# A change to a kernel

A Trainium2 kernel in raw Bass. Each change is traced through the code before it is run; then its result is given, and at the end why.

## The inputs

From the reference program:

~~~python
D_MODEL = 1024
BATCH = 1
SEQ = 512
DEPTH = 1
PLE_DIM = 256
ATTN_HEADS = 8
ATTN_HEAD_DIM = 64
ATTN_WIDTH = ATTN_HEADS * ATTN_HEAD_DIM
Q_BLOCK = 128
CONV_WIDTH = ATTN_WIDTH
CONV_K = 3
N_BRANCH = 2
PEER_HEADS = 8
PEER_NKEYS = 128
PEER_N_EXPERTS = PEER_NKEYS * PEER_NKEYS
PEER_QDIM = 256
PEER_HALF = PEER_QDIM // 2
PEER_TOPK = 16
TOKEN_CHUNK = 128
EPS = 1e-6
IN_SIZES = [ATTN_WIDTH, ATTN_WIDTH, ATTN_WIDTH, ATTN_HEADS,
            CONV_WIDTH, CONV_WIDTH, CONV_WIDTH, D_MODEL, D_MODEL]
IN_TOTAL = sum(IN_SIZES)
IN_SPLITS = np.cumsum(IN_SIZES)[:-1].tolist()
kernel_name = "fox_shortconv_peer_hybrid"
_drawn_inputs = setup_inputs
def setup_inputs(seed: int = 0) -> dict:
    key = jax.random.key(seed)
    ks = jax.random.split(key, 20)
    D = D_MODEL
    f32 = jnp.float32
    nrm = lambda k, shape, s: jax.random.normal(k, shape, f32) * s
    return {
        "x": nrm(ks[0], (BATCH, SEQ, D), 1.0),
        "p": nrm(ks[1], (DEPTH, BATCH, SEQ, PLE_DIM), 1.0),
        "g_mix": 1.0 + nrm(ks[2], (DEPTH, D), 0.02),
        "w_in": nrm(ks[3], (DEPTH, D, IN_TOTAL), D ** -0.5),
        "b_f": jax.random.uniform(ks[4], (DEPTH, ATTN_HEADS), f32, 1.0, 6.0),
        "conv_w": nrm(ks[5], (DEPTH, CONV_K, CONV_WIDTH), CONV_K ** -0.5),
        "w_branch": nrm(ks[6], (DEPTH, N_BRANCH, ATTN_WIDTH, D), ATTN_WIDTH ** -0.5),
        "w_out": nrm(ks[7], (DEPTH, D, D), D ** -0.5),
        "g_ffn": 1.0 + nrm(ks[8], (DEPTH, D), 0.02),
        "w_peer_q": nrm(ks[9], (DEPTH, D, PEER_HEADS, PEER_QDIM), D ** -0.5),
        "peer_k1": nrm(ks[10], (DEPTH, PEER_HEADS, PEER_NKEYS, PEER_HALF), PEER_HALF ** -0.5),
        "peer_k2": nrm(ks[11], (DEPTH, PEER_HEADS, PEER_NKEYS, PEER_HALF), PEER_HALF ** -0.5),
        "peer_u": nrm(ks[12], (DEPTH, PEER_N_EXPERTS, D), D ** -0.5),
        "peer_v": nrm(ks[13], (DEPTH, PEER_N_EXPERTS, D), PEER_HEADS ** -0.5),
        "g_ple": 1.0 + nrm(ks[14], (DEPTH, D), 0.02),
        "w_ple_gate": nrm(ks[15], (DEPTH, D, D), D ** -0.5),
        "w_ple_proj": nrm(ks[16], (DEPTH, PLE_DIM, D), PLE_DIM ** -0.5),
        "g_final": 1.0 + nrm(ks[17], (D,), 0.02),
    }
def setup_inputs(seed=0):
    import zlib
    import numpy as np
    out = dict(_drawn_inputs(seed))
    spreads = {}
    factors = {'g_ple': 42.925, 'g_final': 8.249}
    for name, (base, spread) in spreads.items():
        noise = np.random.default_rng([zlib.crc32(name.encode()), seed]).standard_normal(out[name].shape)
        drawn = base * np.exp(spread * noise) if base else spread * noise
        out[name] = __import__('jax').numpy.asarray(drawn.astype(out[name].dtype))
    for name, factor in factors.items():
        out[name] = (out[name] * factor).astype(out[name].dtype)
    return out
~~~

## The kernel

This version passes the check below. Parts that the changes do not touch are left out, as marked.

~~~python
from contextlib import ExitStack
import concourse.bass as bass
from concourse import mybir
F32 = mybir.dt.float32
F32R = mybir.dt.float32r
BF16 = mybir.dt.bfloat16
U32 = mybir.dt.uint32
ALU = mybir.AluOpType
ACT = mybir.ActivationFunctionType
AX = mybir.AxisListType
P = 128
T = 512
# ... lines 13 to 21 left out
PH = 8
NK = 128
TOPK = 16
HK = PH * TOPK
# ... lines 26 to 34 left out
U_PQ = U_OUT + DC
N_PQ = 2 * PH
PLAIN_PQ = 3
U_DENSE = U_PQ + N_PQ
GB = 8
GROUPS = NK // GB
EARLY = GROUPS - 1
DENSE = T - P
IN_BUFS = 8
IN_LAG = 4
# ... lines 45 to 51 stand in the diff
TILE_ORDER = (1, 2, 3, 0)
BATCH = 16
BATCHES = HK // BATCH
ROWS = 8
ROW_LAG = 5
U_V0 = U_DENSE + NK
U_PLE = U_DENSE + 2 * NK
U_GATE = U_PLE + 3
N_UNITS = U_GATE + DC
END_ORDER = (1, 2, 0, 3)
RAW = 4
# ... lines 63 to 76 left out
ZERO = 1024
ZEROS = NK * DENSE // ZERO
# ... lines 79 to 83 left out
    return 26 + (i - 65) * 2 // 7 if i < 198 else 64 + (i - 198) * 4 // 13
def picks_at(step):
    return [k for k in range(HK) if (k // 2 if k < BATCH else BATCH // 2 + (k - BATCH) * 7 // 8) == step]
def rows_at(step):
    return [k for k in range(HK) if BATCH // 2 + k * 7 // 8 == step]
def batch_at(step):
    return [b for b in range(BATCHES) if BATCH // 2 + 3 + BATCH * 7 // 8 * b == step]
def low_by_dve(n):
# ... lines 92 to 104 stand in the diff
    return U_DENSE + PAIR_U <= n < U_DENSE + PAIR_END
def pair_of(n):
    return (n - U_DENSE - PAIR_U) // 2
def highs_before(n):
    return sum(not paired(k) for k in range(n))
def kept_before(u):
    return sum(not paired(U_DENSE + k) for k in range(u))
def peer_block_kernel(nc, xT, pT, stream, w_f, b_f, conv_w, gains, keysT, gate_dram, gelu_dram, outT):
    ctx = ExitStack()
    with ctx:
        def sb(name, shape, dt, where=ctx):
            return where.enter_context(nc.sbuf_tensor(name, shape, dt))
# ... lines 117 to 121 left out
        tokens = ExitStack()
        hh = sb("hh", [P, DC, T], F32R, tokens)
        hl = sb("hl", [P, DC, T], F32R, tokens)
        tokens.close()
        rows = sb("rows", [P, ROWS, D], F32)
        raw = sb("raw", [P, RAW, UW], F32)
# ... lines 128 to 135 left out
        iota_k = sb("iota_k", [P, TOPK], BF16)
# ... lines 137 to 179 left out
        score_at = sb("score_at", [P, HK], U32)
        row_at = sb("row_at", [P, HK], U32)
        pick_g = sb("pick_g", [P, HK], F32)
        picked = sb("picked", [P, HK], F32)
        pick_w = sb("pick_w", [P, HK], F32)
# ... lines 185 to 190 left out
        gate_at = sb("gate_at", [P, TT - 1, HK], U32)
        gate_val = sb("gate_val", [P, TT - 1, HK], F32)
# ... lines 193 to 197 left out
        v12 = sb("v12", [P, TT, N_PQ, TOPK], F32, rt)
        i12 = sb("i12", [P, TT, N_PQ, TOPK], U32, rt)
        gsum = sb("gsum", [P, 2, PH], F32, rt)
        plain = ExitStack()
        xh = sb("xh", [P, DC, T], F32R, plain)
        xl = sb("xl", [P, DC, T], F32R, plain)
        plain.close()
        rs = ExitStack()
        cand = sb("cand", [P, PH, TOPK, TOPK], F32, rs)
        i12b = sb("i12b", [P, N_PQ, TOPK], BF16, rs)
# ... lines 208 to 214 stand in the diff
        earlier = sb("earlier", [P, HK], F32, rs)
        rs.close()
        rt.close()
        quarters = ExitStack()
        th = sb("th", [P, 4, KHALF, THALF], F32R, quarters)
        tl = sb("tl", [P, 4, KHALF, THALF], F32R, quarters)
        sums = sb("sums", [P, 4, KHALF * P], F32, quarters)
        product_one = sb("product_one", [P, 2, THALF], F32, quarters)
# ... lines 223 to 247 left out
        raw_in = [sem(f"raw_in{i}") for i in range(RAW)]
# ... lines 249 to 295 left out
        chosen_ready = sem("chosen_ready")
        zero_set = sem("zero_set")
        zero_out = sem("zero_out")
# ... lines 299 to 303 left out
        t_ready = sem("t_ready")
        th_done = sem("th_done")
        tl_done = sem("tl_done")
        sums_ready = sem("sums_ready")
        pair_hi = sem("pair_hi")
        pair_lo = sem("pair_lo")
# ... lines 310 to 353 left out
        dve_own = sem("dve_own")
# ... lines 355 to 364 left out
        def wait_low(eng, n):
            if paired(n):
                eng.wait_ge(pair_lo, 4 * pair_of(n) + 2)
            elif low_by_dve(n):
# ... lines 369 to 372 left out
        def _(sp):
            def load_x(i):
                sp.dma_start(x[:, 2 * i:2 * i + 2, :], xT[2 * i:2 * i + 2].rearrange("c p t -> p c t")).then_inc(x_in[i], 16)
            def load_block(b):
                if b >= IN_BUFS:
                    sp.wait_ge(w_done, b - IN_BUFS + 1)
                elif b == 0:
                    sp.wait_ge(unit_used, U_DENSE + PAIR_END)
                    for r in range(TT - 1):
                        sp.wait_ge(scattered[r], 16 * HK)
                sp.wait_ge(score_kept[b % 4], 16 * (b // 4 + 1))
                sp.dma_start(score_in[:, b % IN_BUFS, :], score_dram[b, :, P:]).then_inc(score_back[b % IN_BUFS], 16)
                sp.dma_start(gate[:, b % IN_BUFS, :], gates[:, b, :]).then_inc(gate_in[b % IN_BUFS], 16)
            gates_flat = gates.rearrange("b a t -> b (a t)")
            def clear_gates(i):
                if i == 0:
                    sp.wait_ge(zero_set, 1)
                sp.dma_start(gates_flat[:, ZERO * i:ZERO * (i + 1)], zeros[:]).then_inc(zero_out, 16)
            for n in range(N_UNITS):
                m = n - U_V0
                for i in {0: (0,), 1: (1,), 2: (2, 3)}.get(n, ()):
                    load_x(i)
                for i in range(ZEROS):
                    if U_PQ + 9 + i // 2 == n:
                        clear_gates(i)
                if 0 <= m - IN_LAG < NK:
                    load_block(m - IN_LAG)
                if n >= RAW:
                    wait_low(sp, n - RAW)
                if n == U_PLE:
                    sp.dma_start(raw[:, n % RAW, :].rearrange("p (k t) -> p k t", k=2), pT).then_inc(raw_in[n % RAW], 16)
                elif U_PLE < n < U_GATE:
                    sp.dma_start(raw[:, n % RAW, :], stream[U_PLE + 5 * (n - U_PLE - 1)]).then_inc(raw_in[n % RAW], 16)
                elif n >= U_GATE:
                    half, kk = divmod(n - U_GATE, 4)
                    first = U_PLE + 5 * half + 1
                    part = stream[first:first + 4, :, 2 * P * kk:2 * P * (kk + 1)]
                    sp.dma_start(raw[:, n % RAW, :].rearrange("p (j w) -> p j w", j=4),
                                 part.rearrange("j p w -> p j w")).then_inc(raw_in[n % RAW], 16)
                else:
                    sp.dma_start(raw[:, n % RAW, :], stream[n]).then_inc(raw_in[n % RAW], 16)
            for i, tile in enumerate(END_ORDER):
                for half in range(2):
                    k = 2 * i + half
                    sp.wait_ge(out_ready, k + 1)
                    sp.dma_start(outT[4 * half:4 * (half + 1), :, tile * P:(tile + 1) * P].rearrange("c p t -> p c t"),
                                 outb[:, k % 4, :].rearrange("p (c t) -> p c t", c=4)).then_inc(stored[k % 4], 16)
            for i in range(4):
                sp.wait_ge(stored[i], 32)
        @block.gpsimd
        def _(pool):
# ... lines 424 to 438 left out
            nc.gpsimd.iota(iota_k[:], pattern=[[1, TOPK]], base=0, channel_multiplier=0,
# ... lines 440 to 442 left out
            def low(n):
# ... lines 444 to 446 left out
                nc.gpsimd.tensor_tensor(wl[:, n % SL, :], raw[:, n % RAW, :], wh[:, n % SL, :].bitcast(F32),
                                        ALU.subtract).then_inc(lo_done, 1)
            gate_list = gates.rearrange("b a t -> (b a t)").unsqueeze(1)
            def scatter(i):
                r, h = HEAD_ORDER[i // TOPK]
                if i == 0:
                    pool.wait_ge(zero_out, 16 * ZEROS)
                if i % TOPK == 0:
                    pool.wait_ge(gates_ready, PH * r + h + 1)
                    if h > 0:
                        pool.wait_ge(scattered[r], 16 * TOPK * h)
                if i == 0 or pace(i) > pace(i - 1):
                    pool.wait_ge(unit_used, U_DENSE + pace(i))
                k = TOPK * h + i % TOPK
# ... lines 461 to 466 left out
            for n in range(U_PQ + SL - 1, U_DENSE + SL):
# ... lines 468 to 494 left out
        def _(pe):
# ... lines 496 to 541 left out
            for j in range(4):
# ... lines 543 to 550 left out
                values(j, hh, wl, False, True).then_inc(unit_used, 1)
# ... lines 552 to 681 left out
            def score_chunk(u, c, which):
                if c == 0 and which == 0:
                    if u < 2:
                        pe.wait_ge(pq_out, N_PQ)
                    elif u >= PAIR_END and u < PAIR_END + 2:
                        pe.wait_ge(part_added, 4 * (PAIR_N - 2 + u - PAIR_END) + 1)
                    else:
                        pe.wait_ge(early_done, kept_before(u - 1))
                    wait_low(pe, U_DENSE + u)
# ... lines 691 to 702 left out
            def quarter(p, block, bank, bh, bl, start, stop):
# ... lines 704 to 710 left out
            def tokens(k, j):
                at = (slice(None), slice(k * KHALF, (k + 1) * KHALF), slice(j * THALF, (j + 1) * THALF))
                return hh[at], hl[at]
            def product(p, block, bank, half, bh, bl):
                return quarter(p, block, psum[bank + p % 2][:, half * THALF:(half + 1) * THALF], bh, bl, True, True)
            def pair_products(p):
                pe.wait_ge(pair_lo, 4 * p + 1)
                if p < 2:
                    pe.wait_ge(early_done, kept_before(PAIR_U - 1 + p))
                else:
                    pe.wait_ge(part_kept, p - 1)
                product(p, A11, 6, 0, *tokens(0, 0)).then_inc(made, 1)
                if p >= 2:
                    pe.wait_ge(part_added, 4 * (p - 1))
                product(p, A12, 0, 0, *tokens(1, 0)).then_inc(made, 1)
                pe.wait_ge(pair_lo, 4 * p + 2)
                product(p, A22, 4, 1, th[:, T4], tl[:, T4]).then_inc(made, 1)
                pe.wait_ge(pair_lo, 4 * p + 3)
                product(p, S1, 2, 0, th[:, T1], tl[:, T1]).then_inc(made, 1)
                product(p, S2, 0, 1, th[:, T2], tl[:, T2]).then_inc(made, 1)
                pe.wait_ge(pair_lo, 4 * p + 4)
                product(p, S3, 2, 1, th[:, T3], tl[:, T3]).then_inc(made, 1)
                product(p, S4, 4, 0, *tokens(1, 1)).then_inc(unit_used, 2)
# ... lines 734 to 738 left out
            pe.wait_ge(th_done, 4)
            pe.wait_ge(tl_done, 4)
            for p in range(PAIR_N):
                pair_products(p)
            for u in range(PAIR_END, NK):
# ... lines 744 to 746 left out
                if u == NK - TAIL_U + 1:
                    pe.wait_ge(part_added, 4 * PAIR_N)
# ... lines 749 to 802 left out
            pe.wait_ge(row_added, HK)
# ... lines 804 to 856 left out
        def _(act):
# ... lines 858 to 860 left out
            def high(n):
                act.wait_ge(raw_in[n % RAW], 16 * (n // RAW + 1))
                nc.scalar.activation(wh[:, n % SL, :], raw[:, n % RAW, :], ACT.Copy).then_inc(hi_done, 1)
# ... lines 864 to 874 left out
            def normed_high(k, c):
                act.wait_ge(hf_ready, DC * k + c + 1)
                nc.scalar.activation(hh[:, c, :], psum[4 + c % 2], ACT.Copy).then_inc(hh_ready, 1)
# ... lines 878 to 995 left out
            for c in range(DC):
# ... lines 997 to 1001 left out
                nc.scalar.activation(hh[:, c, :], merged[:, c, :], ACT.Copy).then_inc(mh_ready, 1)
# ... lines 1003 to 1043 left out
            def scores_out(u):
                act.wait_ge(unit_used, U_DENSE + u + 1)
# ... lines 1046 to 1048 left out
                if u < PAIR_U - SL or u >= PAIR_END:
                    next_high(U_DENSE + u)
# ... lines 1051 to 1055 left out
            def pair_high(p, k):
                n = U_DENSE + PAIR_U + 2 * p
                base = 4 * (p % 2) * UW
                if k == 0:
                    act.wait_ge(unit_used, n - 4 if p == 0 else n - 2)
                    act.wait_ge(raw_in[n % RAW], 16 * (n // RAW + 1))
                    part, block = raw[:, n % RAW, :], A11
                elif k == 1:
                    act.wait_ge(raw_in[(n + 1) % RAW], 16 * ((n + 1) // RAW + 1))
                    part, block = raw[:, (n + 1) % RAW, KHALF * P:], A22
                else:
                    act.wait_ge(sums_ready, 2 * p + k - 1)
                    part, block = sums[:, 2 * (k - 2):2 * (k - 1), :].rearrange("p s w -> p (s w)"), S1 if k == 2 else S3
                at = base + block * KHALF * P
                width = KHALF * P if k == 1 else 2 * KHALF * P
                nc.scalar.activation(wh_flat[:, at:at + width], part, ACT.Copy).then_inc(pair_hi, 1)
# ... lines 1072 to 1076 left out
            def keep_pair(p):
                act.wait_ge(part_added, 4 * p + 4)
                keep(PAIR_U + 2 * p)
                keep(PAIR_U + 2 * p + 1)
            def high_of_next(p, k):
                if p + 1 < PAIR_N:
                    pair_high(p + 1, k)
                else:
                    act.wait_ge(unit_used, U_DENSE + PAIR_END - 2)
                    high(U_DENSE + PAIR_END + k)
            def pair_steps(p):
# ... lines 1088 to 1093 left out
                high_of_next(p, 3)
                if p == PAIR_N - 1:
                    act.wait_ge(unit_used, U_DENSE + PAIR_END)
                    high(U_DENSE + PAIR_END + 4)
                    high(U_DENSE + PAIR_END + 5)
                    keep_pair(p)
                    high(U_DENSE + PAIR_END + 6)
                    high(U_DENSE + PAIR_END + 7)
# ... lines 1102 to 1108 stand in the diff
            def gelu(b):
                if b >= NK:
                    return
                act.wait_ge(score_back[b % IN_BUFS], 16 * (b // IN_BUFS + 1))
                if b == LEAD:
                    act.wait_ge(early_done, kept_before(NK))
                elif 2 <= b < LEAD or b > LEAD + 1:
                    act.wait_ge(wsplit, b - 1)
# ... lines 1117 to 1122 left out
                    act.wait_ge(unit_used, U_V0 + b - RING + 1)
                nc.scalar.activation(act_h[:, b % RING, :], act_bank(b), ACT.Copy).then_inc(wcopy, 1)
            for u in range(NK):
                for r in range(TT):
                    if EXP_AT[r] == u:
                        act.wait_ge(top_ready, r + 1)
                        nc.scalar.activation(top[:], top[:], ACT.Exp).then_inc(gexp, 1)
                if not paired(U_DENSE + u):
# ... lines 1131 to 1142 stand in the diff
                    act.wait_ge(x_turned, 1)
                    nc.scalar.activation(sparse_sum[:], pairs[2][:], ACT.Copy).then_inc(sum_copied, 1)
                step = u - NK
                if step >= -LEAD:
                    high_act(step + LEAD)
                if -LEAD - 2 <= step < -2:
                    gelu(step + LEAD + 2)
            gelu(LEAD)
            gelu(LEAD + 1)
            for step in range(NK):
                high_act(step + LEAD)
                gelu(step + LEAD + 2)
                for batch in batch_at(step):
                    act.wait_ge(picks_in[batch], 16 * BATCH)
                    part = slice(BATCH * batch, BATCH * (batch + 1))
# ... lines 1158 to 1160 left out
            def std_of(tile):
                if tile == 0:
                    act.wait_ge(row_added, HK)
# ... lines 1164 to 1170 left out
            def high2(i):
                cols = slice(END_ORDER[i] * P, (END_ORDER[i] + 1) * P)
                for half in range(2):
                    act.wait_ge(hf2_ready, 2 * i + half + 1)
                    nc.scalar.activation(hh[:, 4 * half:4 * (half + 1), cols],
# ... lines 1176 to 1229 left out
        def _(dve):
            chain = [0]
            def mark(ins):
                chain[0] += 1
                ins.then_inc(dve_own, 1)
            def link(ins):
                mark(ins)
                dve.wait_ge(dve_own, chain[0])
            def add_square(k, c):
# ... lines 1239 to 1241 left out
                else:
                    dve.wait_ge(sq_used, DC * k + c)
                    nc.vector.tensor_tensor(rstd[:], psum[4 + c % 2], rstd[:], ALU.add).then_inc(sq_used, 1)
            def norm(k):
                dve.wait_ge(std_ready, k + 1)
                link(nc.vector.reciprocal(factor[:], factor[:]))
                for tt in range(TT):
                    nc.vector.tensor_scalar(rstd[:, tt * P:(tt + 1) * P], ident[:], factor[:, tt:tt + 1], None,
                                            ALU.mult).then_inc(diag_ready, 1)
                dve.wait_ge(row_ready, k + 1)
                for c in range(DC + 1):
                    if c < DC:
                        if c >= 2:
                            dve.wait_ge(h_ready, DC * k + c - 1)
                        nc.vector.scalar_tensor_tensor(out=psum[4 + c % 2], in0=x[:, c, :], scalar=gain[:, k, c:c + 1],
                                                       in1=psum[7][:], op0=ALU.mult, op1=ALU.mult).then_inc(hf_ready, 1)
                    if c >= 1:
                        dve.wait_ge(hf_ready, DC * k + c)
                        dve.wait_ge(hh_ready, DC * k + c)
                        nc.vector.tensor_tensor(hl[:, c - 1, :], psum[4 + (c - 1) % 2], hh[:, c - 1, :].bitcast(F32),
                                                ALU.subtract).then_inc(h_ready, 1)
            def plain_low(k, high_part, low_part, c):
                dve.wait_ge(xh_ready, DC * k + c + 1)
                nc.vector.scalar_tensor_tensor(out=low_part[:, c, :], in0=x[:, c, :], scalar=gain[:, k, c:c + 1],
                                               in1=high_part[:, c, :].bitcast(F32), op0=ALU.mult,
                                               op1=ALU.subtract).then_inc(xl_ready, 1)
# ... lines 1268 to 1278 left out
            nc.vector.tensor_tensor(wf_l[:], wf[:], wf_h[:].bitcast(F32), ALU.subtract).then_inc(wf_split, 1)
# ... lines 1280 to 1295 left out
            nc.vector.tensor_tensor(logf[:], fz[:], fa[:], ALU.subtract).then_inc(logf_ready, 1)
            dve.wait_ge(cum_ready, 1)
            nc.vector.tensor_copy(cum[:], psum[5][0:HEADS, :]).then_inc(cum_out, 1)
            nc.vector.tensor_scalar(ncum[:], psum[5][0:HEADS, :], -1.0, None, ALU.mult).then_inc(cum_out, 1)
            def mix_out(m):
                kind, pair = MIX[m], (m - 2) // 5
                dve.wait_ge(unit_used, U_MIX + m + 1)
                if kind == "x":
                    dve.wait_ge(mix_act, by_act(m))
                    nc.vector.tensor_tensor(z[:, TAPS - 1:], psum[m % 3][:], c_in, ALU.mult).then_inc(mix_dve, 1)
                    dve.wait_ge(mix_dve, by_dve(m) + 1)
                    link(nc.vector.tensor_scalar(cv, z[:, 2:2 + T], convw[:, 2, pair:pair + 1], None, ALU.mult))
                    for tap in (1, 0):
                        link(nc.vector.scalar_tensor_tensor(out=cv, in0=z[:, tap:tap + T], scalar=convw[:, tap, pair:pair + 1],
                                                            in1=cv, op0=ALU.mult, op1=ALU.add))
                    return
                nc.vector.tensor_tensor(cv, psum[m % 3][:], cv, ALU.mult).then_inc(mix_dve, 1)
                dve.wait_ge(mix_dve, by_dve(m) + 1)
                link(nc.vector.tensor_copy(conv_h[:, pair, :], cv))
                link(nc.vector.tensor_tensor(conv_l[:, pair, :], cv, conv_h[:, pair, :].bitcast(F32), ALU.subtract))
            def pair_done(pair):
                dve.wait_ge(pv_done, 2 * TT * (pair + 1))
                bank = psum[6 + pair % 2]
                link(nc.vector.tensor_copy(attn_h[:, pair, :], bank[:]))
                nc.vector.tensor_tensor(attn_l[:, pair, :], bank[:], attn_h[:, pair, :].bitcast(F32),
                                        ALU.subtract).then_inc(pair_out, 1)
            for pair in range(PAIRS):
                for s in range(2 * TT):
# ... lines 1324 to 1332 left out
                    link(nc.vector.tensor_tensor(diag, diag, mask[:], ALU.add))
                    nc.vector.tensor_reduce(nmax[:, g % 3:g % 3 + 1], bank[:, 0:(qi + 1) * P], AX.X, ALU.max,
                                            negate=True).then_inc(max_ready, 1)
                    dve.wait_ge(exp_done, g + 1)
                    link(nc.vector.reciprocal(rsum[:, g % 3:g % 3 + 1], rsum[:, g % 3:g % 3 + 1]))
                    row = probs[g % 3][:, 0:(qi + 1) * P]
                    nc.vector.tensor_scalar(row, row, rsum[:, g % 3:g % 3 + 1], None, ALU.mult).then_inc(probs_ready, 1)
# ... lines 1340 to 1342 left out
            def split_merged(c):
                dve.wait_ge(mg_out, c + 1)
                dve.wait_ge(mh_ready, c + 1)
                nc.vector.tensor_tensor(hl[:, c, :], merged[:, c, :], hh[:, c, :].bitcast(F32), ALU.subtract).then_inc(ml_ready, 1)
            for dc in range(DC):
# ... lines 1348 to 1353 left out
                mark(nc.vector.tensor_tensor(sig_a[:, dc % 2, :], psum[b + 2][:], sig_a[:, dc % 2, :], ALU.mult))
                link(nc.vector.tensor_tensor(sig_c[:, dc % 2, :], psum[b + 3][:], sig_c[:, dc % 2, :], ALU.mult))
                nc.vector.tensor_tensor(merged[:, dc, :], sig_a[:, dc % 2, :], sig_c[:, dc % 2, :], ALU.add).then_inc(mg_out, 1)
            split_merged(DC - 1)
            for dc in range(DC):
                dve.wait_ge(unit_used, U_OUT + dc + 1)
                nc.vector.tensor_tensor(x[:, dc, :], psum[dc % 4][:], x[:, dc, :], ALU.add).then_inc(wo_out, 1)
# ... lines 1361 to 1364 left out
            plain_low(1, xh, xl, DC - 1)
            norm(1)
            def low(n):
                dve.wait_ge(hi_done, highs_before(n + 1))
                nc.vector.tensor_tensor(wl[:, n % SL, :], raw[:, n % RAW, :], wh[:, n % SL, :].bitcast(F32),
                                        ALU.subtract).then_inc(low_own, 1)
            routed = [0.0]
# ... lines 1372 to 1378 stand in the diff
            def best(rows, us=0.0):
                own = [0] * len(rows)
                for step in range(5):
                    for k, (values, vals, idx) in enumerate(rows):
                        if step:
                            dve.wait_ge(dve_own, own[k])
                        half = slice(0, 8) if step < 3 else slice(8, 16)
                        if step in (0, 3):
                            mark(nc.vector.max(vals[:, half], values))
                        elif step in (1, 4):
                            mark(nc.vector.max_index(idx[:, half], vals[:, half], values))
                        else:
                            mark(nc.vector.match_replace(values, vals[:, half], values, MASKED))
                        own[k] = chain[0]
                        beside(us)
            for n in range(N_PQ):
                dve.wait_ge(sc_out, n + 1)
                best([(scores[:, n % 2, tt, :], v12[:, tt, n, :], i12[:, tt, n, :]) for tt in range(TT)])
                dve.wait_ge(dve_own, chain[0])
# ... lines 1398 to 1430 stand in the diff
                mine = alone if tt else pick_g
                nc.vector.tensor_tensor(mine[:].rearrange("p (h k) -> p h k", h=PH), top[:],
                                        gsum[:, 0, :].unsqueeze(2).to_broadcast([P, PH, TOPK]),
                                        ALU.mult).then_inc(chosen_ready, 1)
                dve.wait_ge(chosen_ready, 3 * (r + 1))
                first, second = chosen[:, r % 2, 0, :], chosen[:, r % 2, 1, :]
                if tt == 0:
                    link(nc.vector.scalar_tensor_tensor(out=picked[:], in0=first, scalar=float(NK), in1=second, op0=ALU.mult, op1=ALU.add))
                    nc.vector.tensor_scalar(row_at[:], picked[:], float(NK * U_V0), None, ALU.add).then_inc(pick_ready, 1)
                    nc.vector.tensor_scalar(score_at[:], picked[:], float(T), token[:, 0:1], ALU.mult, ALU.add).then_inc(pick_ready, 1)
                    continue
                link(nc.vector.scalar_tensor_tensor(out=picked[:], in0=second, scalar=float(NK), in1=first, op0=ALU.mult, op1=ALU.add))
                link(nc.vector.tensor_scalar(gate_at[:, r, :], picked[:], float(DENSE), token[:, tt - 1:tt], ALU.mult, ALU.add))
                nc.vector.tensor_copy(gate_val[:, r, 0:TOPK], alone[:, 0:TOPK]).then_inc(gates_ready, 1)
                for h in range(1, PH):
                    n, own = TOPK * h, slice(TOPK * h, TOPK * (h + 1))
                    same = cand[:].rearrange("p h a b -> p (h a b)")[:, 0:TOPK * n].rearrange("p (k j) -> p k j", j=n)
                    link(nc.vector.tensor_tensor(same, picked[:, own].unsqueeze(2).to_broadcast([P, TOPK, n]),
                                                 picked[:, 0:n].unsqueeze(1).to_broadcast([P, TOPK, n]), ALU.is_equal))
                    beside(0.1 + 0.02 * n)
                    link(nc.vector.tensor_tensor(same, same, alone[:, 0:n].unsqueeze(1).to_broadcast([P, TOPK, n]), ALU.mult))
                    beside(0.1 + 0.02 * n)
                    link(nc.vector.tensor_reduce(earlier[:, own], same, AX.X, ALU.add))
                    nc.vector.tensor_tensor(gate_val[:, r, own], alone[:, own], earlier[:, own], ALU.add).then_inc(gates_ready, 1)
                    beside(0.3 + 0.02 * n)
# ... lines 1456 to 1458 left out
            def weigh(b):
# ... lines 1460 to 1464 left out
                nc.vector.tensor_tensor(bank, bank, gate[:, b % IN_BUFS, :], ALU.mult).then_inc(w_done, 1)
            def low_act(b):
# ... lines 1467 to 1469 left out
                nc.vector.tensor_tensor(act_l[:, b % RING, :], act_bank(b), act_h[:, b % RING, :].bitcast(F32),
                                        ALU.subtract).then_inc(wsplit, 1)
            def add_row(k):
# ... lines 1473 to 1477 left out
                nc.vector.scalar_tensor_tensor(out=sparse_sum[:], in0=rows[:, k % ROWS, :], scalar=pick_w[:, k:k + 1],
                                               in1=sparse_sum[:], op0=ALU.mult, op1=ALU.add).then_inc(row_added, 1)
            def left_low():
                if low_due[0] < U_DENSE + PAIR_U:
                    low(low_due[0])
                    low_due[0] += 1
            def tokens(part, k, j):
# ... lines 1485 to 1518 stand in the diff
                n, half = U_DENSE + PAIR_U + 2 * p, KHALF * P
                first, second = raw[:, n % RAW, :], raw[:, (n + 1) % RAW, :]
                return n, first[:, 0:half], first[:, half:], second[:, 0:half], second[:, half:]
            def pair_sums_1(p):
                n, a11, a12, a21, a22 = pair_parts(p)
                if p >= 1:
                    dve.wait_ge(pair_lo, 4 * p)
                else:
                    dve.wait_ge(tl_done, 4)
                for k in (n, n + 1):
                    dve.wait_ge(raw_in[k % RAW], 16 * (k // RAW + 1))
                link(nc.vector.tensor_tensor(sums[:, 0, :], a21, a22, ALU.add))
                nc.vector.tensor_tensor(sums[:, 1, :], sums[:, 0, :], a11, ALU.subtract).then_inc(sums_ready, 1)
            def pair_sums_2(p):
                n, a11, a12, a21, a22 = pair_parts(p)
                nc.vector.tensor_tensor(sums[:, 2, :], a11, a21, ALU.subtract)
                dve.wait_ge(sums_ready, 2 * p + 1)
                nc.vector.tensor_tensor(sums[:, 3, :], a12, sums[:, 1, :], ALU.subtract).then_inc(sums_ready, 1)
            def pair_low(p, k):
                n, half = U_DENSE + PAIR_U + 2 * p, KHALF * P
                dve.wait_ge(pair_hi, 4 * p + k + 1)
                if k == 0:
                    part, block = raw[:, n % RAW, :], A11
                elif k == 1:
                    part, block = raw[:, (n + 1) % RAW, half:], A22
                else:
                    dve.wait_ge(sums_ready, 2 * p + k - 1)
                    part, block = sums[:, 2 * (k - 2):2 * (k - 1), :].rearrange("p s w -> p (s w)"), S1 if k == 2 else S3
                at = 4 * (p % 2) * UW + block * half
# ... lines 1548 to 1553 stand in the diff
                a, b, c = (psum[2 * k + p % 2][:].rearrange("p (h t) -> p h t", h=2) for k in range(3))
                for unit in (u, u + 1):
                    dve.wait_ge(score_kept[unit % 4], 16 * (unit // 4))
                dve.wait_ge(made, 6 * p + 5)
                dve.wait_ge(part_kept, p + 1)
                nc.vector.tensor_tensor(g[:, 0:2], a, product_one[:, p % 2, :].unsqueeze(1).to_broadcast([P, 2, THALF]),
                                        ALU.add).then_inc(part_added, 1)
                dve.wait_ge(made, 6 * p + 6)
                dve.wait_ge(part_added, 4 * p + 1)
                nc.vector.tensor_tensor(g[:, 2], b[:, 1], g[:, 1], ALU.add).then_inc(part_added, 1)
                dve.wait_ge(part_added, 4 * p + 2)
                nc.vector.tensor_tensor(g[:, 1:4:2], b[:, 0:1].to_broadcast([P, 2, THALF]), g[:, 1:3], ALU.add).then_inc(part_added, 1)
                dve.wait_ge(unit_used, U_DENSE + u + 2)
                dve.wait_ge(part_added, 4 * p + 3)
                nc.vector.tensor_tensor(g[:, 1:3], c, g[:, 1:3], ALU.add).then_inc(part_added, 1)
            def low_of_next(p, k):
                if p + 1 < PAIR_N:
                    pair_low(p + 1, k)
                else:
# ... lines 1573 to 1580 stand in the diff
                if p >= 1:
                    add_parts(p - 1)
                for k in range(4):
                    low_of_next(p, k)
                if p + 2 < PAIR_N:
                    pair_sums_1(p + 2)
                    pair_sums_2(p + 2)
            low(U_DENSE + PAIR_END + 4)
            low(U_DENSE + PAIR_END + 5)
            add_parts(PAIR_N - 1)
            low(U_DENSE + PAIR_END + 6)
            low(U_DENSE + PAIR_END + 7)
            for u in range(PAIR_END, NK):
                low(U_DENSE + u + SL)
                if u == NK - LEAD - 1:
                    weigh(0)
                elif u >= NK - LEAD:
                    weigh(u - NK + LEAD + 1)
                    low_act(u - NK + LEAD)
            for step in range(NK):
                weigh(step + LEAD + 1)
                low_act(step + LEAD)
                for batch in batch_at(step):
                    dve.wait_ge(pick_gelu, batch + 1)
                    part = slice(BATCH * batch, BATCH * (batch + 1))
                    nc.vector.tensor_tensor(pick_w[:, part], picked[:, part], pick_g[:, part], ALU.mult).then_inc(pick_weight, 1)
# ... lines 1607 to 1617 left out
            def scale2(i):
                tile = END_ORDER[i]
                dve.wait_ge(std2_ready, tile + 1)
                link(nc.vector.reciprocal(std2[:, tile:tile + 1], std2[:, tile:tile + 1]))
                if i >= 2:
                    dve.wait_ge(turned2, 2 * (i - 1))
                nc.vector.tensor_scalar(normed[i % 2], xt[tile], std2[:, tile:tile + 1], None, ALU.mult).then_inc(normed2, 1)
            def gained(bank, k, half):
                return (bank.rearrange("p (c t) -> p c t", c=4),
                        gain[:, k, 4 * half:4 * (half + 1)].unsqueeze(2).to_broadcast([P, 4, P]))
            def gain2(i):
                for half in range(2):
# ... lines 1630 to 1633 left out
                    nc.vector.tensor_tensor(hf2[:, half, :].rearrange("p (c t) -> p c t", c=4), bank, g, ALU.mult).then_inc(hf2_ready, 1)
            def split2(i):
                cols = slice(END_ORDER[i] * P, (END_ORDER[i] + 1) * P)
                for half in range(2):
                    dve.wait_ge(hh2_ready, 2 * i + half + 1)
                    high = hh[:, 4 * half:4 * (half + 1), cols].bitcast(F32)
                    nc.vector.tensor_tensor(hl[:, 4 * half:4 * (half + 1), cols], hf2[:, half, :].rearrange("p (c t) -> p c t", c=4),
                                            high, ALU.subtract).then_inc(hl2_ready, 1)
# ... lines 1642 to 1662 left out
            def scale3(i):
# ... lines 1664 to 1667 left out
                nc.vector.tensor_scalar(part, part, std3[:, i:i + 1], None, ALU.mult).then_inc(left3, 1)
            def out(i):
                for half in range(2):
# ... lines 1671 to 1675 left out
                    nc.vector.tensor_tensor(outb[:, k % 4, :].rearrange("p (c t) -> p c t", c=4), bank, g, ALU.mult).then_inc(out_ready, 1)
            for step in range(2 * TT):
# ... lines 1678 to 1683 left out
                nc.vector.tensor_tensor(upd[:, step % 2, :], sg[:, step % 2, :], emb[half][:, tile, :], ALU.mult).then_inc(upd_ready, 1)
                dve.wait_ge(upd_ready, step + 1)
                part = xt[tile][:, half * T:(half + 1) * T]
                nc.vector.tensor_tensor(part, part, upd[:, step % 2, :], ALU.add).then_inc(x3_ready, 1)
                if step == TT - 1:
                    dve.wait_ge(squared3, TT)
                    nc.vector.tensor_scalar(bias3[:], ssq3[:, 0, :], 1.0 / D, EPS, ALU.mult, ALU.add).then_inc(bias_ready, 1)
# ... lines 1691 to 1728 left out
    for half in range(2):
# ... lines 1730 to 1757 left out
~~~

## The check

Each version is built for the chip and then run in the instruction-level simulator with its race detector on. The run must end, and the outputs must be finite and agree with the reference within bounds. A version can fail by a data race, a semaphore race, a deadlock, NaN or inf, wrong values, a read of memory that it has not written, or a refusal by the build. The simulator fills memory that was never written with NaN and refuses most reads of bytes that still belong to an earlier tile.

## Change 1, to the kernel above

~~~diff
--- before.py
+++ after.py
@@ -45,7 +45,7 @@
 LEAD = 4
 LOW_LAG = 1
 POOL_U = 5
-PACE = 3.95
+PACE = 4.1
 TAIL_U = 9
 LAST = 4
 RING = 8
@@ -92,13 +92,14 @@
     return n >= U_DENSE + POOL_U + SL
 def lows_before(n, by_dve):
     return sum(low_by_dve(k) == by_dve and not paired(k) for k in range(n))
-EXP_AT = (5, 19, 35, 51)
-PAIR_U = 64
-PAIR_N = 28
+EXP_AT = (5, 17, 30, 42)
+TOP_A = 4
+CANDS = TOP_A * TOPK + (TOPK - TOP_A) * TOP_A
+PAIR_U = 48
+PAIR_N = 36
 PAIR_END = PAIR_U + 2 * PAIR_N
 THALF = T // 2
 KHALF = DC // 2
-T_AT = 54
 A11, A12, A22, S1, S2, S3, S4 = range(7)
 T1, T2, T3, T4 = range(4)
 def paired(n):
@@ -208,7 +209,8 @@
         top = sb("top", [P, PH, TOPK], F32, rs)
         topj = sb("topj", [P, PH, TOPK], U32, rs)
         rank = sb("rank", [P, 2, HK], U32, rs)
-        rankb = sb("rankb", [P, 2, HK], BF16, rs)
+        rankb = sb("rankb", [P, 3, HK], BF16, rs)
+        place = sb("place", [P, 3, HK], BF16, rs)
         onehot = sb("onehot", [P, HK, TOPK], BF16, rs)
         chosen = sb("chosen", [P, 2, 2, HK], F32, rs)
         alone = sb("alone", [P, HK], F32, rs)
@@ -1102,7 +1104,8 @@
             def token_quarter(k):
                 act.wait_ge(t_ready, k + 1)
                 which = (T1, T2, T4, T3)[k]
-                nc.scalar.activation(th[:, which].rearrange("p c t -> p (c t)"), sums[:, 0:2, :].rearrange("p s w -> p (s w)"),
+                half = slice(2 * (k % 2), 2 * (k % 2) + 2)
+                nc.scalar.activation(th[:, which].rearrange("p c t -> p (c t)"), sums[:, half, :].rearrange("p s w -> p (s w)"),
                                      ACT.Copy).then_inc(th_done, 1)
             def act_bank(b):
                 return psum[6 + b % 2 if b < LEAD else b % 2][:, 0:DENSE]
@@ -1131,12 +1134,17 @@
                     scores_out(u)
                 elif u % 2 == 0:
                     pair_steps(pair_of(U_DENSE + u))
-                if T_AT <= u < T_AT + 4:
-                    token_quarter(u - T_AT)
                 if u == PAIR_U - 5:
                     pair_high(0, 0)
                     pair_high(0, 1)
                 elif u == PAIR_U - 4:
+                    token_quarter(0)
+                elif u == PAIR_U - 3:
+                    token_quarter(1)
+                    token_quarter(2)
+                elif u == PAIR_U - 2:
+                    token_quarter(3)
+                elif u == PAIR_U - 1:
                     pair_high(0, 2)
                     pair_high(0, 3)
                 if u == NK - TAIL_U + 2:
@@ -1372,7 +1380,7 @@
             low_due = [U_DENSE + POOL_U + SL]
             def beside(us):
                 routed[0] += us
-                if routed[0] >= PACE:
+                if routed[0] >= PACE and low_due[0] < U_DENSE + PAIR_U:
                     routed[0] -= PACE
                     low(low_due[0])
                     low_due[0] += 1
@@ -1398,33 +1406,48 @@
                 nc.vector.memset(gsum[:, 0, 0:1], 0.0).then_inc(sc_used, 1)
             for r, tt in enumerate(TILE_ORDER):
                 vv = v12[:, tt].rearrange("p (h s) k -> p h s k", s=2)
-                link(nc.vector.tensor_tensor(cand[:], vv[:, :, 0, :].unsqueeze(3).to_broadcast([P, PH, TOPK, TOPK]),
-                                             vv[:, :, 1, :].unsqueeze(2).to_broadcast([P, PH, TOPK, TOPK]), ALU.add))
-                best([(cand[:, h, :, :].rearrange("p a b -> p (a b)"), top[:, h, :], topj[:, h, :]) for h in range(PH)], 0.39 if r else 0.0)
+                slots = cand[:].rearrange("p h a b -> p h (a b)")
+                wide = slots[:, :, 0:TOP_A * TOPK].rearrange("p h (a b) -> p h a b", a=TOP_A)
+                deep = slots[:, :, TOP_A * TOPK:CANDS].rearrange("p h (a b) -> p h a b", b=TOP_A)
+                mark(nc.vector.tensor_tensor(wide, vv[:, :, 0, 0:TOP_A].unsqueeze(3).to_broadcast([P, PH, TOP_A, TOPK]),
+                                             vv[:, :, 1, :].unsqueeze(2).to_broadcast([P, PH, TOP_A, TOPK]), ALU.add))
+                link(nc.vector.tensor_tensor(deep, vv[:, :, 0, TOP_A:].unsqueeze(3).to_broadcast([P, PH, TOPK - TOP_A, TOP_A]),
+                                             vv[:, :, 1, 0:TOP_A].unsqueeze(2).to_broadcast([P, PH, TOPK - TOP_A, TOP_A]), ALU.add))
+                best([(slots[:, h, 0:CANDS], top[:, h, :], topj[:, h, :]) for h in range(PH)], 0.26 if r else 0.0)
                 dve.wait_ge(dve_own, chain[0])
                 link(nc.vector.tensor_copy(gsum[:, 1, :], top[:, :, 0]))
                 nc.vector.tensor_tensor(top[:], top[:], gsum[:, 1, :].unsqueeze(2).to_broadcast([P, PH, TOPK]),
                                         ALU.subtract).then_inc(top_ready, 1)
                 tj = topj[:].rearrange("p h k -> p (h k)")
                 mark(nc.vector.tensor_scalar(rank[:, 0, :], tj, 4, None, ALU.logical_shift_right))
-                mark(nc.vector.tensor_scalar(rank[:, 1, :], tj, TOPK - 1, None, ALU.bitwise_and))
+                mark(nc.vector.tensor_scalar(rank[:, 1, :], tj, 2, None, ALU.logical_shift_right))
+                mark(nc.vector.tensor_copy(rankb[:, 2, :], tj))
                 mark(nc.vector.tensor_copy(i12b[:], i12[:, tt]))
-                dve.wait_ge(dve_own, chain[0] - 1)
-                link(nc.vector.tensor_copy(rankb[:], rank[:]))
-                beside(2.5 if r else 0.0)
+                dve.wait_ge(dve_own, chain[0] - 2)
+                link(nc.vector.tensor_copy(rankb[:, 0:2, :], rank[:]))
+                beside(1.4 if r else 0.0)
+                link(nc.vector.scalar_tensor_tensor(out=place[:, 0, :], in0=rankb[:, 1, :], scalar=float(TOPK - TOP_A),
+                                                    in1=rankb[:, 0, :], op0=ALU.subtract, op1=ALU.max))
+                link(nc.vector.tensor_scalar(place[:, 2, :], place[:, 0, :], float(TOP_A), float(TOP_A * (TOPK - TOP_A)), ALU.mult, ALU.add))
+                link(nc.vector.scalar_tensor_tensor(out=place[:, 2, :], in0=place[:, 0, :], scalar=float(TOPK),
+                                                    in1=place[:, 2, :], op0=ALU.mult, op1=ALU.min))
+                link(nc.vector.tensor_tensor(place[:, 1, :], rankb[:, 2, :], place[:, 2, :], ALU.subtract))
+                beside(1.0 if r else 0.0)
                 ii = i12b[:].rearrange("p (h s) k -> p h s k", s=2)
                 for side in range(2):
                     if side == 1:
                         dve.wait_ge(chosen_ready, 3 * r + 1)
-                    link(nc.vector.tensor_tensor(onehot[:], rankb[:, side, :].unsqueeze(2).to_broadcast([P, HK, TOPK]),
+                    link(nc.vector.tensor_tensor(onehot[:], place[:, side, :].unsqueeze(2).to_broadcast([P, HK, TOPK]),
                                                  iota_k[:].unsqueeze(1).to_broadcast([P, HK, TOPK]), ALU.is_equal))
-                    beside(2.5 if r else 0.0)
+                    beside(2.3 if r else 0.0)
                     hot4 = onehot[:].rearrange("p (h k) r -> p h k r", h=PH)
                     link(nc.vector.tensor_tensor(hot4, hot4, ii[:, :, side, :].unsqueeze(2).to_broadcast([P, PH, TOPK, TOPK]),
                                                  ALU.mult))
-                    beside(2.5 if r else 0.0)
-                    nc.vector.tensor_reduce(chosen[:, r % 2, side, :], onehot[:], AX.X, ALU.add).then_inc(chosen_ready, 1)
-                    beside(2.3 if r else 0.0)
+                    beside(1.3 if r else 0.0)
+                    for width in (8, 4, 2):
+                        link(nc.vector.tensor_tensor(onehot[:, :, 0:width], onehot[:, :, 0:width], onehot[:, :, width:2 * width], ALU.add))
+                    nc.vector.tensor_tensor(chosen[:, r % 2, side, :], onehot[:, :, 0], onehot[:, :, 1], ALU.add).then_inc(chosen_ready, 1)
+                    beside(1.7 if r else 0.0)
                 dve.wait_ge(gexp, r + 1)
                 link(nc.vector.tensor_reduce(gsum[:, 0, :], top[:], AX.X, ALU.add))
                 link(nc.vector.reciprocal(gsum[:, 0, :], gsum[:, 0, :]))
@@ -1485,34 +1508,6 @@
                 return part[:, k * KHALF:(k + 1) * KHALF, j * THALF:(j + 1) * THALF].bitcast(F32)
             quarter_a = sums[:, 0:2, :].rearrange("p s w -> p (s w)").rearrange("p (c t) -> p c t", c=KHALF)
             quarter_b = sums[:, 2:4, :].rearrange("p s w -> p (s w)").rearrange("p (c t) -> p c t", c=KHALF)
-            def difference(k, j, k2, j2, made_so_far):
-                if made_so_far:
-                    dve.wait_ge(tl_done, made_so_far)
-                mark(nc.vector.tensor_tensor(quarter_a, tokens(hh, k, j), tokens(hh, k2, j2), ALU.subtract))
-                link(nc.vector.tensor_tensor(quarter_b, tokens(hl, k, j), tokens(hl, k2, j2), ALU.subtract))
-                left_low()
-                nc.vector.tensor_tensor(quarter_a, quarter_a, quarter_b, ALU.add).then_inc(t_ready, 1)
-            def minus_last(k, j, made_so_far):
-                dve.wait_ge(tl_done, made_so_far)
-                link(nc.vector.tensor_tensor(quarter_a, tokens(hh, k, j), quarter_a, ALU.subtract))
-                left_low()
-                nc.vector.tensor_tensor(quarter_a, quarter_a, tokens(hl, k, j), ALU.add).then_inc(t_ready, 1)
-            def token_low(k):
-                dve.wait_ge(th_done, k + 1)
-                dve.wait_ge(t_ready, k + 1)
-                which = (T1, T2, T4, T3)[k]
-                nc.vector.tensor_tensor(tl[:, which], quarter_a, th[:, which].bitcast(F32), ALU.subtract).then_inc(tl_done, 1)
-            dve.wait_ge(zero_out, 16 * ZEROS)
-            difference(0, 1, 0, 0, 0)
-            token_low(0)
-            minus_last(1, 1, 1)
-            token_low(1)
-            minus_last(1, 0, 2)
-            token_low(2)
-            difference(1, 1, 0, 1, 3)
-            token_low(3)
-            while low_due[0] < U_DENSE + PAIR_U:
-                left_low()
             wh_flat = wh[:].rearrange("p s w -> p (s w)")
             wl_flat = wl[:].rearrange("p s w -> p (s w)")
             def pair_parts(p):
@@ -1548,6 +1543,34 @@
                 width = half if k == 1 else 2 * half
                 nc.vector.tensor_tensor(wl_flat[:, at:at + width], part, wh_flat[:, at:at + width].bitcast(F32),
                                         ALU.subtract).then_inc(pair_lo, 1)
+            def token_low(k, quarter):
+                dve.wait_ge(th_done, k + 1)
+                dve.wait_ge(t_ready, k + 1)
+                which = (T1, T2, T4, T3)[k]
+                nc.vector.tensor_tensor(tl[:, which], quarter, th[:, which].bitcast(F32), ALU.subtract).then_inc(tl_done, 1)
+            dve.wait_ge(zero_out, 16 * ZEROS)
+            while low_due[0] < U_DENSE + PAIR_U:
+                left_low()
+            pair_low(0, 0)
+            pair_low(0, 1)
+            mark(nc.vector.tensor_tensor(quarter_a, tokens(hh, 0, 1), tokens(hh, 0, 0), ALU.subtract))
+            link(nc.vector.tensor_tensor(quarter_b, tokens(hl, 0, 1), tokens(hl, 0, 0), ALU.subtract))
+            nc.vector.tensor_tensor(quarter_a, quarter_a, quarter_b, ALU.add).then_inc(t_ready, 1)
+            dve.wait_ge(t_ready, 1)
+            link(nc.vector.tensor_tensor(quarter_b, tokens(hh, 1, 1), quarter_a, ALU.subtract))
+            nc.vector.tensor_tensor(quarter_b, quarter_b, tokens(hl, 1, 1), ALU.add).then_inc(t_ready, 1)
+            token_low(0, quarter_a)
+            dve.wait_ge(tl_done, 1)
+            dve.wait_ge(t_ready, 2)
+            link(nc.vector.tensor_tensor(quarter_a, tokens(hh, 1, 0), quarter_b, ALU.subtract))
+            nc.vector.tensor_tensor(quarter_a, quarter_a, tokens(hl, 1, 0), ALU.add).then_inc(t_ready, 1)
+            token_low(1, quarter_b)
+            dve.wait_ge(tl_done, 2)
+            link(nc.vector.tensor_tensor(quarter_b, tokens(hh, 1, 1), tokens(hh, 0, 1), ALU.subtract))
+            link(nc.vector.tensor_tensor(quarter_b, quarter_b, tokens(hl, 1, 1), ALU.add))
+            nc.vector.tensor_tensor(quarter_b, quarter_b, tokens(hl, 0, 1), ALU.subtract).then_inc(t_ready, 1)
+            token_low(2, quarter_a)
+            token_low(3, quarter_b)
             def add_parts(p):
                 u = PAIR_U + 2 * p
                 g = gout[:, u % 4:u % 4 + 2, :].rearrange("p u (h t) -> p (u h) t", h=2)
@@ -1573,8 +1596,8 @@
                     low(U_DENSE + PAIR_END + k)
             pair_sums_1(0)
             pair_sums_2(0)
-            for k in range(4):
-                pair_low(0, k)
+            pair_low(0, 2)
+            pair_low(0, 3)
             pair_sums_1(1)
             pair_sums_2(1)
             for p in range(PAIR_N):
~~~

### Trace

1. The diff, hunk by hunk.
- `PACE` 3.95 to 4.1: how often DVE's `beside` emits a `low`.
- `EXP_AT` becomes (5, 17, 30, 42); `TOP_A` and `CANDS` are new; `PAIR_U` 64 to 48, `PAIR_N` 28 to 36; `T_AT` goes.
- `rankb` gains a third row; `place` is a new bf16 [P, 3, HK].
- `token_quarter` reads `sums` halves alternately.
- ACT's loop places `token_quarter` at PAIR_U-4 to PAIR_U-2 and `pair_high(0, 2)`, `(0, 3)` at PAIR_U-1.
- `beside` gets a bound on `low_due`.
- The candidate table shrinks to 112 entries, with new rank arithmetic and a folding add in place of the reduce.
- DVE's quarter code moves after `pair_low` and now alternates `quarter_a` and `quarter_b`.
- `pair_low(0, 0)` and `(0, 1)` move ahead of the quarters, hence ahead of `pair_sums_1(0)`.

2. Constants. PAIR_END = 48 + 72 = 120, and the old value was 64 + 56 = 120, so the tail is unchanged. CANDS = 4*16 + 12*4 = 112. For rows sorted in descending order, a top-16 sum needs (a+1)(b+1) <= 16; with a >= 4 that gives b <= 2. The 112 slots cover every needed pair.

3. Decoding j. `place0` = max((j>>2) - 12, j>>4). j = 0 gives 0; j = 63 gives max(3, 3) = 3; j = 64 gives max(4, 4) = 4; j = 111 gives max(15, 6) = 15. `place2` = min(16a, 4a + 48): a = 3 gives 48, a = 4 gives 64, a = 15 gives 108. Then b = j - place2: 63 - 48 = 15, 64 - 64 = 0, 111 - 108 = 3. All values stay below 256 and are exact in bf16. Values are right.

4. Is any operand read before its write lands here? `wide` is marked and `deep` linked, so both are complete before `best`. Of the marks rank0, rank1, rankb2 and i12b, `chain[0] - 2` covers the two rank writes; the next `link` covers the rest. Each `place` write is linked. The folds over widths 8, 4 and 2 are linked, with output exactly over in0 and disjoint from in1; only one term per row can be nonzero, and an index up to 127 is exact. The next `onehot` write waits `chosen_ready` 3r+1, or 3(r+1) for the next tile. Closed.

5. Space: `rankb` adds 256 bytes and `place` 768, inside `rs`. With `rs` near 19.5 KiB, this lies below the 32 KiB of `xh` and `xl` in the same region. No growth of the peak.

6. Could a `low` before `top_ready` need a high that ACT issues only after that exp? The printed pair blocks imply SL = 8 (two buffers of 4 UW), and `next_high` is taken as u + 8. Charge per tile with r >= 1: 40*0.26 = 10.4, then 13.0; the head loop adds 30.38. Before top_ready 2: 40.78/4.1 gives 9 lows, units 13 to 21; highs through 24 exist before u = 17. Before top_ready 3: 94.56 gives 23 lows, through 35; highs reach 37. Before top_ready 4: 148.34 gives 36, bounded to 35 lows, through 47, whose high is issued at u = 39, before 42. No cycle. In the other direction, the `gexp` waits need lows through 20, 33 and 43, while DVE has emitted through 25, 38 and 47. Closed as well.

7. Quarters. T1 goes into a, T2 into b, T4 into a after `token_low(0)`, which waited `th_done` 1; T3 goes into b after `token_low(1)`, which waited `th_done` 2. ACT's `half` for k = 0..3 is a, b, a, b, which matches. T3 = hh11 - hh01 + hl11 - hl01, as `difference(1, 1, 0, 1)` gave. ACT order: pair_high 0, 1 at u = 43; quarters at 44 to 46; pair_high 2, 3 at 47, waiting `sums_ready`. DVE runs pair_low 0, 1, quarters, sums, pair_low 2, 3. The orders agree, and the `tl_done` 4 wait in `pair_sums_1(0)` keeps its `sums` writes behind the quarters. No deadlock.

8. Who still needs `raw` when `pair_lo` reaches 2? SP loads unit n after `wait_low(sp, n - RAW)`, and for a paired unit `wait_low` is `eng.wait_ge(pair_lo, 4 * pair_of(n) + 2)`. For pair 0 that value is 2, for both units 48 and 49. In the old order `pair_sums_1(0)` and `pair_sums_2(0)` stood before `pair_low(0, 0)` on DVE, so pair_lo = 2 followed the reads of a11, a12, a21 and a22. Now `pair_low(0, 0)` and `pair_low(0, 1)` bring pair_lo to 2 before the quarters, and the sums come after them.

9. SP at n = U_DENSE + 52. `load_x` has ended; `clear_gates` ended at U_PQ + 9 + 23 = U_DENSE + 16; `load_block` starts only at U_V0 + IN_LAG. The one wait is pair_lo >= 2, then `sp.dma_start(raw[:, n % RAW, :], stream[n])` writes the slot of unit 48. Unit 53 does the same to the slot of unit 49, also on pair_lo >= 2.

10. Does anything hold that DMA until `pair_sums_1(0)` has read? That routine waits `tl_done` 4 and `raw_in[k % RAW]` >= 16*(k//RAW + 1). The latter is a lower bound met already by unit 48's load; a later load does not invalidate it and it does not block SP. `pair_sums_1(0)` reads a21, a22 and a11, and `pair_sums_2(0)` reads a11, a21 and a12 from the same slots. No SP wait names `sums_ready`. Between pair_lo = 2 and the sums stand all the quarter operations and four ACT copies gated on `th_done`, so the DMA has room to land first. S1 and S3 would then use units 52 and 53.

11. Later pairs: in iteration p the sums for p + 2 follow `low_of_next(p, ...)`, and pair p + 2's `pair_low` runs in iteration p + 1, so sums precede lows. Pair 1's sums also precede its lows. The fault is limited to pair 0. ACT's reads of raw are covered by `pair_hi` before `pair_lo`.

12. Ranking: the unordered DMA write of units 52 and 53 against DVE's pair-0 sum reads exists on every schedule. Wrong values would follow from it, but the race detector should meet the access first. A semaphore report on `raw_in` is a smaller possibility. The forecast is a data race on `raw`.

Verdict before the run: it fails with a data race (chance of passing: 4 in 100).

### Result

The version failed with a data race.

~~~text
RaceCondition: Single-core race (core 0)
READ(raw) without proper synchronization with prior op WRITE(raw) that updates raw_in1 to 512, but this READ only waited on raw_in1 >= 496. The prior op is SDMA packets on HWDGE queue of SP (qSPDynamicHW) engines 0,1,2,3,4,5,6,7,8,9,10,11,12,13,14,15 (#177 on engine 0).
Prior Instruction I-352 :  SP DMACopy wait:S[pair_lo]>=2 out=[dt.float32@raw_set+1024:[[4096, 128], [1, 1024]]] in=[dt.float32@stream_set+16384000:[[1024, 128], [1, 1024]]] queue=qSPDynamicHW mode=Copy oob_is_err=True cce_op=AluOpType.bypass single_packet=False ant_dge_precooked=True  update:S[raw_in1]+=16
Current Instruction I-18915 : DVE TensorTensor wait:S[raw_in1]>=496 out=[dt.float32@sums_set:[[2048, 128], [1, 512]]] in=[dt.float32@raw_set+1024:[[4096, 128], [1, 512]], dt.float32@raw_set+1536:[[4096, 128], [1, 512]]] op=AluOpType.add  update:S[dve_own]++1
~~~

## Trying a fix

Steps 8 to 10 found this: I-352 is SP's load of stream unit 125 into slot 1 on pair_lo>=2; I-18915 is pair_sums_1(0) adding a21 and a22, with raw_in1>=496 against 512. SP must also wait for both sums, leaving DVE's new order intact.

~~~diff
--- before.py
+++ after.py
@@ -402,4 +402,6 @@
                 if n >= RAW:
                     wait_low(sp, n - RAW)
+                    if paired(n - RAW):
+                        sp.wait_ge(sums_ready, 2 * pair_of(n - RAW) + 2)
                 if n == U_PLE:
                     sp.dma_start(raw[:, n % RAW, :].rearrange("p (k t) -> p k t", k=2), pT).then_inc(raw_in[n % RAW], 16)
~~~

For pair 0, sums_ready 2 follows every sum that reads slots 0 and 1, while pair_lo covers the high and low reads. The sums need only units already loaded, so no wait cycle arises; for later pairs the count is reached before the lows. No buffer or counter is added. What remains is a second fault behind the first, in the tail, the pool pacing or the left-out lines, which the stopped run never reached. Chance of passing: 82 in 100.

The patched version passed the check.

The run confirms that the patched version passes the check; it was not run on a chip. The patch cures the fault: for pair 0 it orders both reloads after the last of the four sums that `pair_sums_1(0)` and `pair_sums_2(0)` make. For later pairs the new wait adds no order, since their sums already precede their lows. The loads of units 52 and 53 can no longer overlap the quarters, which no correct order allows while the sums come after the quarters. By the printed code, calling `pair_low(0, 1)` after `pair_sums_2(0)` would also do; that was not run.

## Why change 1 failed

A slot may be refilled only after its last read, and the Trainium skill's page "Trainium Architecture — The Big Picture" says that engines synchronize only through semaphores. In the passing kernel DVE ran `pair_sums_1(0)` and `pair_sums_2(0)` before `pair_low(0, 0)`, so the count SP waits for implied that the sums had read `raw`. A chip would be harmed too: the load could replace the weights under the sums, giving wrong S1 to S4 (not run).

The trace in hindsight. The forecast was right. Steps 8 to 10 decided it: the release at `pair_lo` 2, the moved sums, and `raw_in` as a lower bound that does not stop SP. The message settles the doubt in step 12 between a semaphore report and a data race.

Step 5 has "`rs` near 19.5 KiB"; the printed tiles add up to 19,456 bytes, which is 19.0 KiB, and the conclusion stands. Step 10 has "four ACT copies gated on `th_done`", but those copies wait for `t_ready` and raise `th_done`, for which DVE's `token_low` waits. It names only S1 and S3, but `pair_low(0, 2)` and `pair_low(0, 3)` split two blocks each, so S2 and S4 are exposed as well. Step 6 rests on left-out lines for SL = 8 and for `next_high` as u + 8.

Step 11's claim that later pairs are safe holds against the printed loop. The patched version puts its wait on every pair, and by that order it holds nothing back past pair 0.

To carry over. When a change moves the instructions that raise a count used to free a buffer, list every reader of that buffer and check that each still finishes before the count reaches the value the refilling DMA waits for, or that another wait orders the DMA after that reader.
